# A change to a kernel

A Trainium2 kernel in raw Bass. Each change is traced through the code before it is run; then its result is given, and at the end why.

## The inputs

From the reference program:

~~~python
D_MODEL = 1024
BATCH = 1
SEQ = 256
DEPTH = 2
HEAD_DIM = 64
POOL_WIDTH = D_MODEL // 4
POOL_WINDOWS = (2, 4, 8, 16)
N_POOL_GROUPS = len(POOL_WINDOWS)
POOL_GC = POOL_WIDTH // N_POOL_GROUPS
ATTN_WIDTH = D_MODEL - POOL_WIDTH
N_ATTN_HEADS = ATTN_WIDTH // HEAD_DIM
DIL_PATTERNS = ((128, 1), (512, 4), (2048, 16))
HEADS_PER_PATTERN = N_ATTN_HEADS // len(DIL_PATTERNS)
ROT_DIM = HEAD_DIM // 4
ROPE_THETA = 500000.0
BLK = 128
D_FF = 4 * D_MODEL
PLE_DIM = 256
EPS = 1e-6
DEPTH_2 = 1
GRID_W = 64
CTX_LEN = 256
DN_HEADS = 4
DN_DK = 128
DN_DV = 128
DN_KEY = DN_HEADS * DN_DK
DN_VAL = DN_HEADS * DN_DV
DN_CONV = 3
CHUNK = 64
SC_WIDTH = 512
SC_CONV = 3
FN_GROUPS = 4
FN_GROUP_DIM = 128
FN_WIDTH = FN_GROUPS * FN_GROUP_DIM
N_BRANCH = 3
D_FF_2 = ((8 * D_MODEL // 3 + 255) // 256) * 256
IN_SIZES = (2 * DN_KEY + DN_VAL, DN_VAL, 4 * DN_HEADS, 3 * SC_WIDTH, FN_WIDTH)
N_IN = 2 * DN_KEY + DN_VAL + DN_VAL + 4 * DN_HEADS + 3 * SC_WIDTH + FN_WIDTH
def setup_inputs(seed=0):
    out = dict(first_inputs(seed))
    for name, value in second_inputs(seed + 1).items():
        if name != "x":
            out[name + "_2"] = value
    return out
def setup_inputs(seed=0):
    import zlib
    import numpy as np
    out = dict(_drawn_inputs(seed))
    spreads = {}
    factors = {'norm1': 4.89,
     'pool_scale': 5.317,
     'norm3': 200.0,
     'ctx_2': 34.408,
     'c_ctx_2': 52.512,
     'norm1_g_2': 6.743,
     'dn_onorm_g_2': 178.795,
     'b_gate_2': 8.0,
     'norm2_g_2': 64.0,
     'final_g_2': 28.112,
     'norm2': 7.203,
     'dn_a_log_2': 3.393,
     'dn_dt_bias_2': 3.375,
     'w_fn_out_2': 3.956}
    for name, (base, spread) in spreads.items():
        noise = np.random.default_rng([zlib.crc32(name.encode()), seed]).standard_normal(out[name].shape)
        drawn = base * np.exp(spread * noise) if base else spread * noise
        out[name] = jnp.asarray(drawn.astype(out[name].dtype))
    for name, factor in factors.items():
        out[name] = (out[name] * factor).astype(out[name].dtype)
    return out
~~~

## The kernel

This version passes the check below. Parts that the changes do not touch are left out, as marked.

~~~python
from contextlib import ExitStack
import numpy as np
import concourse.bass as bass
from concourse import mybir
F32 = mybir.dt.float32
F32R = mybir.dt.float32r
I32 = mybir.dt.int32
ALU = mybir.AluOpType
ACT = mybir.ActivationFunctionType
AX = mybir.AxisListType
P = 128
T = 256
TT = T // P
D = 1024
KT = D // P
DEPTH = 2
HEAD = 64
GROUPS = ((128, 1), (512, 4), (2048, 16))
HPG = 4
POOL_WINDOWS = (2, 4, 8, 16)
ROT = HEAD // 4
# ... lines 22 to 29 left out
QSCALE = HEAD ** -0.5
# ... lines 31 to 44 left out
LATE_MODS = 8
ROPE_MOVES = 16 * 4
def const_columns():
    at, out = 0, {}
# ... lines 49 to 58 left out
def const_tables():
# ... lines 60 to 68 left out
    half = ROT // 2
# ... lines 70 to 115 left out
    out, at = {}, DEPTH * LV
# ... lines 117 to 125 left out
FILL = {"ctx": dict(ba=1, norm=2, tok=1, T0=1, T1=1, T2=1, T3=1, P=1, x0=1, u1=1, u3=1, s0=1,
# ... lines 127 to 130 left out
LAT_EXTRA = {"P": [("mod", 16)], "x0": [("mod", 17), ("modr", 8)], "z1": [("modc", 8)],
             "z2": [("mod", 18)], "x2": [("mod", 19), ("modr", 9)], "t2": [("modc", 9)],
             "z3": [("mod", 20)], "x3": [("mod", 21), ("modr", 10)], "t3": [("modc", 10)],
             "z4": [("mod", 22)], "x4": [("mod", 23), ("modr", 11)], "t4": [("modc", 11)]}
# ... lines 135 to 140 left out
        self.full, self.free = full, free
# ... lines 142 to 155 left out
    def bank(self, name):
        return self.uses[name]
# ... lines 158 to 166 left out
def filler(part, step, between=None):
    left = dict(FILL[part])
    def fill(point, most=None):
        for entry in LAT_EXTRA.get(point, []) if between else []:
            between(*entry)
# ... lines 172 to 177 left out
def heads(b):
    return [HPG * g + 2 * b + i for g in range(3) for i in range(2)]
HEADS = heads(0) + heads(1)
CTX_LAYER = 1
# ... lines 182 to 208 stand in the diff
V_ORDER = [x for k, x in ATT[0] if k == "V"]
CAT_ORDER = [2 + x if k == "V" else 0 for k, x in ATT[0] if k in ("V", "pool")]
def up_at(j):
    return 14 + j if j < 2 else 13 + 2 * j
# ... lines 213 to 215 left out
class Stream:
    def __init__(self):
        self.chunks, self.at, self.split, self.direct = [], {}, {}, {}
    def add(self, name, src, n=CH, direct=False):
        self.at[name] = len(self.chunks)
        kind = self.direct if direct else self.split
        kind[name] = len(kind)
        self.chunks.append((name, src, n))
# ... lines 224 to 227 left out
    def piece(self, name, half):
        return (2 * self.split[name] + half) % PIECES
    def pieces(self, name, half=0):
        return 2 * self.split[name] + half + 1
# ... lines 232 to 235 left out
def two_blocks(nc, a, out):
    K, NK = const_columns()
    V, ROWS_A, NV = vec_columns()
    with ExitStack() as ctx:
        def sb(name, shape, dt=F32):
            return ctx.enter_context(nc.sbuf_tensor(name, shape, dt))
        sems = {}
        def S(name):
            if name not in sems:
                sems[name] = ctx.enter_context(nc.semaphore(name))
            return sems[name]
# ... lines 247 to 263 left out
        modc = sb("mod_cols", [P, 48, 2])
# ... lines 265 to 270 left out
        rstd_w = sb("rstd", [P, T + 4])
# ... lines 272 to 277 left out
        in_hi = [yhi[:, k, :] for k in range(4)] + all_hi[4:]
        in_lo = [ylo[:, k, :] for k in range(4)] + all_lo[4:]
        class Arena:
            def __init__(self, at=0):
                self.at = at
            def __call__(self, *shape):
# ... lines 284 to 289 left out
                elif len(shape) == 3:
# ... lines 291 to 321 left out
        banks = Banks([S(f"bank_full{b}") for b in range(8)], [S(f"bank_free{b}") for b in range(8)])
        block = ctx.enter_context(nc.Block())
        def k_all(w, c, n=256):
            return w[:, c:c + n].rearrange("(k p) n -> p k n", p=P)
# ... lines 326 to 330 left out
        ctx_src = [k_all(w_in2, c) for c in (K2, K2 + 256, V2, V2 + 256)]
        def layer_src(layer):
            w_in, w_out = a["w_in"][layer], a["w_out"][layer]
            w_up, w_down = a["w_up"][layer], a["w_down"][layer]
            src = []
# ... lines 336 to 342 stand in the diff
            src += up[0:2]
            for j in range(UPS):
                src += [down[j]] + up[j + 2:j + 3]
            src += [k_all(a["w_ple"][layer], 512 * c, 512) for c in range(2)]
            src += [k_all(a["w_gate"][layer], 256 * c) for c in range(4)]
            assert len(src) == LAYER_CHUNKS
            return src
        post_src = [k_all(w_in2, c) for c in (0, 256, K2, K2 + 256, V2, V2 + 256, Z2, Z2 + 256)]
        post_src += [k_all(w_in2, c + e) for c in (SB2, SC2, SX2, FN2) for e in (0, 256)]
        for b, name in ((2, "w_fn_out_2"), (1, "w_sc_out_2"), (0, "w_dn_out_2")):
            post_src += [k_all(a["w_gate_2"][0], D * b + 256 * c) for c in range(4)]
            post_src += [k_all(a[name][0], 512 * c, 512) for c in range(2)]
        post_src += [k_all(a["w_o_2"][0], 256 * c) for c in range(4)]
        ffn = []
        for j in range(FF2 // 256):
            ffn += [k_all(a["w_ffn_in_2"][0], 256 * j), k_all(a["w_ffn_in_2"][0], FF2 + 256 * j)]
# ... lines 359 to 363 left out
        def add_direct(entries):
            for kind, x in entries:
                if kind in ("mod", "ctx"):
# ... lines 367 to 374 stand in the diff
                if s == 11:
                    add_direct(direct[early:])
                st.add((layer, s), src[s], CH // 2 if s in (46, 47) else CH)
                add_direct(FFN_EXTRA[layer].get(s - 1, []))
        for layer in range(DEPTH):
            layer_stream(layer)
        for l, src in enumerate(post_src):
            st.add(("post", l), src)
            if l == LAST_FILL:
                add_direct(LAT_MODS)
        def chunk(layer, s):
            if s < LAYER_CHUNKS:
                return layer, s
            return (layer + 1, s - LAYER_CHUNKS) if layer + 1 < DEPTH else ("post", s - LAYER_CHUNKS)
        def split_hi(act, name, halves=(0, 1)):
            n = st.width(name)
            for half in halves:
                slot = st.piece(name, half)
                if half == 0:
                    act.wait_ge(landed[st.slot(name)], st.loads(name))
                v = st.pieces(name, half) - PIECES
                if v > 0:
                    act.wait_ge(pieces_done, v)
                nc.scalar.activation(whi[:, slot, 0:n], raw[:, st.slot(name), n * half:n * (half + 1)],
                                     ACT.Copy).then_inc(hi_ready, 1)
        def split_lo(dve, name, halves=(0, 1)):
            n = st.width(name)
            for half in halves:
                slot = st.piece(name, half)
                dve.wait_ge(hi_ready, st.pieces(name, half))
                nc.vector.tensor_tensor(wlo[:, slot, 0:n], raw[:, st.slot(name), n * half:n * (half + 1)],
                                        whi[:, slot, 0:n].bitcast(F32), ALU.subtract).then_inc(lo_ready, 1)
# ... lines 407 to 414 left out
        def project(pe, name, out_tile, kts, act_hi, act_lo, wait_act=None, first=True, last=True):
            n = st.width(name)
            kp = max(kts // 2, 1)
            ms = n // kp // P
            for half in range(2):
                slot = st.piece(name, half)
                pe.wait_ge(lo_ready, st.pieces(name, half))
                for m in range(ms):
                    bank, c = out_tile(m)
                    o = ps[bank][:, c:c + T]
                    for k in range(kp):
                        f = half * kp + k
                        if wait_act and m == 0:
                            wait_act(f)
                        at = k * ms * P + m * P
                        mm = three(pe, o, whi[:, slot, at:at + P], wlo[:, slot, at:at + P],
                                   act_hi[f], act_lo[f],
                                   start=first and half == 0 and k == 0 and c == 0,
                                   stop=last and half == 1 and k == kp - 1)
                mm.then_inc(pieces_done, 1)
        def project_rows(pe, name, first_bank, hi, lo, first, last, half_way):
            for half in range(2):
                slot = st.piece(name, half)
                pe.wait_ge(lo_ready, st.pieces(name, half))
                for n in range(2):
                    w = slice(512 * n, 512 * (n + 1))
                    for t in range(TT):
                        tok = slice(P * t, P * (t + 1))
                        mm = three(pe, ps[first_bank + 2 * n + t][:, :], hi[half][:, tok], lo[half][:, tok],
                                   whi[:, slot, w], wlo[:, slot, w], start=first and half == 0,
                                   stop=last and half == 1)
                    if last and half == 1 and n == 0:
# ... lines 447 to 456 left out
        def project_whole(pe, name, bank, act):
            pe.wait_ge(landed[st.slot(name)], st.loads(name))
            for m in range(2):
                for k in range(KT):
                    at = 256 * k + P * m
# ... lines 462 to 469 stand in the diff
                    o = ps[bank][:, T * t:T * (t + 1)]
                    for k in range(4):
                        f = 4 * half + k
                        mm = three(pe, o, in_hi[f][:, P * t:P * (t + 1)], in_lo[f][:, P * t:P * (t + 1)],
                                   whi[:, slot, 256 * k:256 * (k + 1)], wlo[:, slot, 256 * k:256 * (k + 1)],
                                   start=half == 0 and k == 0 and t == 0, stop=half == 1 and k == 3)
                mm.then_inc(pieces_done, 1)
        def wide(v, n):
            return v.unsqueeze(1).broadcast_to([P, n, T])
# ... lines 479 to 484 left out
        def pair(b):
            return ps[b][:, :].rearrange("p (m t) -> p m t", m=2)
# ... lines 487 to 565 left out
        def pe_delta(pe, part, d_, take, fill):
            lat = part == "lat"
            told = lambda name, n: (S("dn_" + name), n + (CTX_TOLD[name] if lat else 0))
            C = lambda use: banks.claim(pe, f"{part}_{use}", take())
# ... lines 570 to 1012 left out
        L = Arena()
# ... lines 1014 to 1024 left out
        mx, sm, nb, dm, ex, wl, fac = (stat[:, i, :].rearrange("p (g b i q) -> p g b i q", g=3, b=2, i=2)
# ... lines 1026 to 1029 left out
        PADW = 16
        win = [L(2, PADW + T) for _ in range(5)]
# ... lines 1032 to 1047 left out
        early = Arena(after_tables)
# ... lines 1049 to 1079 left out
        def _(pe):
            full = banks.filled
            tr = lambda o, x: nc.tensor.transpose(o, x, ident)
            def mod_columns(j):
                b = banks.bank(f"mod{j}")
                pe.wait_ge(S("mod_copied"), j + 1)
                for i in range(4):
                    mm = tr(ps[b][:, P * i:P * (i + 1)], rows_of(j)[:, P * i:P * (i + 1)])
                full(mm, b)
            def mod_chunk(i, take):
                j, r = i // 2, i % 2
                if r == 0:
                    banks.claim(pe, f"mod{j}", take())
                b = banks.bank(f"mod{j}")
                name = ("mod", i)
                if i == 0:
                    pe.wait_ge(S("small_tables"), 1)
                pe.wait_ge(landed[st.slot(name)], st.loads(name))
                for k in range(4):
                    mm = nc.tensor.matmul(ps[b][32 * k:32 * (k + 1), :], mod_cond[:, 4 * r + k, :],
                                          raw[:, st.slot(name), 512 * k:512 * (k + 1)], start=r == 0, stop=r == 1,
                                          skip_group_check=True)
                mm.then_inc(direct_done, 1)
# ... lines 1103 to 1110 left out
            def features_first(pair_names, src, arrived):
                for c in range(4):
                    arrived(c)
                    b = pair_names(c)
                    for i in range(2):
                        for t in range(TT):
                            at = P * (2 * c + i)
                            mm = tr(ps[b][:, T * i + P * t:T * i + P * (t + 1)], src[:, t, at:at + P])
# ... lines 1119 to 1132 left out
            for layer in range(DEPTH):
                W = lambda use: banks.wait_full(pe, (layer, use))
                low, high = ring([0, 1, 2, 3]), ring([4, 5, 6, 7] if layer else [6, 7, 4, 5])
                CL = lambda use: banks.claim(pe, (layer, use), low())
                C = lambda use: banks.claim(pe, (layer, use), high())
# ... lines 1138 to 1147 left out
                def scores(n):
                    for hd in HEADS[4 * n:4 * n + 4]:
                        wait("qk_ready", 2 * (hd // HPG) + 2, 6)
                        b = CL(f"s{hd}")
                        lo, m = HEAD * (hd % 2), hd // 2
                        qh, kh = q_r[lo:lo + HEAD, m, :], k_r[lo:lo + HEAD, m, :]
                        nc.tensor.matmul(ps[b][:, 0:P], qh[:, 0:P], kh[:, 0:P], start=True, stop=True)
                        full(nc.tensor.matmul(ps[b][:, P:P + T], qh[:, P:T], kh, start=True, stop=True), b)
                for s in range(6):
                    b = C(f"qk{s}")
                    project(pe, (layer, s), lambda m: (b, T * m), KT, in_hi, in_lo,
                            (lambda f: wait("n1_act", f + 1, KT)) if s == 0 else None)
                    if s == 0:
                        wait("side_landed", 16 * 3, 16 * 3)
                        b = CL("p")
                        for k in range(2):
                            for t in range(TT):
                                mm = tr(ps[b][:, T * k + P * t:T * k + P * (t + 1)], p_tok[:, t, P * k:P * (k + 1)])
                        full(mm, b)
                    elif s == 1:
                        ssq("ssq1", 1, CL("ssq1"))
# ... lines 1169 to 1188 stand in the diff
                        full(tr(ps[b][:, 2 * P:3 * P], e[:, 2 * P:3 * P]), b)
                    elif kind == "V":
                        n = V_ORDER.index(x)
                        wait("probT_ready", 2 * n + 2, 12)
                        wait("v_ready", x // 2 + 1, 3)
                        b = CL(f"pv{x}")
                        for i in range(2):
                            hd = 2 * x + i
                            pt = probT[:, T_ORDER.index(hd) % 4, :]
                            vh = v_t[:, :, HEAD * hd:HEAD * (hd + 1)]
                            o = ps[b][HEAD * i:HEAD * (i + 1), :]
                            nc.tensor.matmul(o[:, 0:T], vh[:, 0, :], pt[:, 0:T], start=True, stop=False,
                                             skip_group_check=True)
# ... lines 1202 to 1211 stand in the diff
                        for i in range(2):
# ... lines 1213 to 1222 stand in the diff
                        project_whole(pe, ("ctx", x), banks.claim(pe, f"ctx_c{x}", high()), hc)
                    elif kind == "ba":
                        ctx_beta_alpha(low)
                def cat_ready(f):
# ... lines 1227 to 1229 left out
                def step():
                    s = todo.pop(0)
                    kind, j = KIND.get(s, ("out", s - 10))
                    if kind == "out":
                        b = C(f"out{j}")
                        project(pe, (layer, s), lambda m: (b, T * m), KT, all_hi, all_lo,
                                cat_ready if j == 0 else None)
                    elif kind == "up":
                        b = C(f"up{j}")
                        project(pe, (layer, s), lambda m: (b, T * m), KT, all_hi, all_lo,
                                (lambda f: wait("n2_act", f + 1, KT)) if j == 0 else None)
                        if j == SSQ2_AT:
                            ssq("ssq2", 2, C("ssq2"))
# ... lines 1243 to 1249 left out
                    for kind, x in FFN_EXTRA[layer].get(s, []):
                        if kind == "mod":
                            mod_chunk(x, high)
                        elif kind == "modc":
                            mod_columns(x)
                if layer == CTX_LAYER:
                    pe_delta(pe, "ctx", D_CTX, high, filler("ctx", step))
# ... lines 1257 to 1259 left out
                for c in range(2):
                    for i in range(2):
                        banks.claim(pe, (layer, f"ple{2 * c + i}"), 4 + 2 * c + i)
                    project(pe, (layer, 46 + c), lambda m: (4 + 2 * c + m // 2, T * (m % 2)), 2, tiles(phi, 0, 2), tiles(plo, 0, 2))
# ... lines 1264 to 1267 left out
                for c in range(4):
# ... lines 1269 to 1271 left out
                    project(pe, (layer, 48 + c), lambda m: (b, T * m), KT, all_hi, all_lo,
                            (lambda f: wait("n3_act", f + 1, KT)) if c == 0 else None)
            take = ring(range(8))
            C = lambda use: banks.claim(pe, use, take())
            def sum_tiles(b, src, signal, before, per):
                for k in range(KT):
                    if k % per == 0:
                        pe.wait_ge(S(signal), before + k // per + 1)
                    mm = nc.tensor.matmul(ps[b][:, 0:T], ones, src[:, k, :], start=k == 0, stop=k == KT - 1)
# ... lines 1281 to 1350 left out
            high = ring([4, 5, 6, 7])
# ... lines 1352 to 1367 left out
            for half in range(2):
                for t in range(TT):
                    c = 2 * half + t
                    pe.wait_ge(S("y_cols"), 4 * (half + 1))
# ... lines 1372 to 1376 left out
        def _(act):
            full = lambda use: banks.wait_full(act, use)
            free = lambda ins, b: ins.then_inc(banks.free[b], 1)
            def mod_copy(j):
                act.wait_ge(direct_done, st.direct["mod", 2 * j + 1] + 1)
                nc.scalar.activation(rows_of(j), ps[banks.bank(f"mod{j}")][:, :], ACT.Copy).then_inc(S("mod_copied"), 1)
# ... lines 1383 to 1413 left out
            act.dma_start(w_ba[:, :, :], k_all(w_in2, BA2, 16)).then_inc(S("w_ba_landed"), 16)
# ... lines 1415 to 1422 left out
            for layer in range(DEPTH):
# ... lines 1424 to 1426 left out
                done = lambda s: act.wait_ge(pieces_done, st.pieces((layer, s), 1))
# ... lines 1428 to 1449 left out
                if layer:
                    split_hi(act, chunk(layer, 1))
                if layer == CTX_LAYER:
# ... lines 1453 to 1455 left out
                nc.scalar.activation(phi[:, :, :], pair(b), ACT.Copy).then_inc(S("p_hi"), 1)
                for s in range(6):
                    if s:
                        split_hi(act, chunk(layer, s + 1))
                    done(s)
                    if s == 1:
# ... lines 1462 to 1465 left out
                        free(nc.scalar.activation(rstd_w[:, :], ps[b][:, 0:T + 4], ACT.Ln, scale=1.0 / D, bias=eps_col), b)
                        act.drain()
                        nc.scalar.activation(rstd_w[:, :], rstd_w[:, :], ACT.Exp, scale=-0.5).then_inc(S("rstd_1"), 1)
# ... lines 1469 to 1471 left out
                    if layer == CTX_LAYER:
                        ctx_rows(s)
                    free(nc.scalar.activation(z_raw[s % 2], pair(bank(f"qk{s}")), ACT.Copy), bank(f"qk{s}"))
                    act.drain().then_inc(S("z_raw"), 1)
                if layer == CTX_LAYER:
                    for c in range(4):
                        b = W(f"ctx{c}")
# ... lines 1479 to 1481 left out
                        for m in range(2):
                            k = 2 * c + m
                            ins = nc.scalar.activation(hc[:, k, :], ps[b][:, T * m:T * (m + 1)], ACT.Identity,
                                                       scale=gains[:, 1, k:k + 1], bias=modc[:, k, 1:2])
# ... lines 1486 to 1492 stand in the diff
                                                   ACT.Copy, scale=rstd_w[:, T + 2 * t:T + 2 * t + 1])
                    free(ins, b)
                    act.drain().then_inc(S("v_ready"), 1)
# ... lines 1496 to 1502 stand in the diff
                            nc.scalar.activation(e, e, ACT.Exp, scale=QSCALE, bias=nb[:, g, batch, i, t:t + 1],
                                                 accum_out=sm[:, g, batch, i, t:t + 1])
                        if n % 6 == 5:
                            wait("top_ready", batch + 1, 2)
# ... lines 1507 to 1520 stand in the diff
                        if i >= 4:
                            W(f"pv{V_ORDER[(i - 4) // 2]}")
# ... lines 1523 to 1538 stand in the diff
                            at = layer * LV + 24 + i
# ... lines 1540 to 1554 stand in the diff
                    nc.scalar.activation(kv, kv, ACT.Silu).then_inc(S("silu"), 1)
                    ln_exp_tables()
                todo = list(range(10, 46))
                def step():
                    s = todo.pop(0)
                    kind, j = KIND.get(s, ("out", s - 10))
                    if kind == "out":
                        if j < 3:
                            split_hi(act, chunk(layer, 12 + j))
                        else:
                            done(13)
                            norm_hi("n2", KT, lambda k: wait("h2_ready", k // 2 + 1, 4) if k % 2 == 0 else None)
                        return
                    split_hi(act, chunk(layer, s + 1))
                    if kind == "up":
                        done(s)
                        b = bank(f"up{j}")
                        free(nc.scalar.activation(relu[j % 2], pair(b), ACT.Relu), b)
# ... lines 1573 to 1583 left out
                    for kind, x in FFN_EXTRA[layer].get(s, []):
                        if kind == "modr":
                            mod_copy(x)
                if layer == CTX_LAYER:
                    act_delta(act, "ctx", D_CTX, filler("ctx", step))
                while todo:
                    step()
                split_hi(act, chunk(layer, 47))
                wait("inv_ms", 1, 1)
                for n in range(2):
                    if n == 0:
                        wait("down_half", 1, 1)
                    else:
                        done(45)
                    free(nc.scalar.activation(down_rows[2 * n], ps[2 * n][:, :], ACT.Copy, scale=inv_ms[:, 0:1]), 2 * n)
                    act.drain().then_inc(S("down_act"), 1)
                split_hi(act, chunk(layer, 48))
                for c in range(4):
                    norm_hi("n3", 2 * KT, lambda k: wait("h3_ready", k // 2 + 1, 4) if k % 2 == 0 else None,
                            range(2 * c, 2 * c + 2))
                    if c == 1:
                        split_hi(act, chunk(layer, 49))
                square_tiles()
                def next_input(c):
                    if layer + 1 < DEPTH:
                        if c == 2:
                            done(51)
                        norm_hi("n1", LV, lambda k: wait("h1_ready", k // 2 + 1, 4) if k % 2 == 0 else None,
                                range(2 * c, 2 * c + 2), in_hi)
# ... lines 1613 to 1629 left out
            done = lambda l: act.wait_ge(pieces_done, st.pieces(("post", l), 1))
            nxt = lambda l: split_hi(act, ("post", l + 1)) if ("post", l + 1) in st.split else None
            rms(W("norm1"), T, 1.0 / D, rstd[:, :], bias=col("eps2")).then_inc(S("post_rstd"), 1)
            for k in range(KT):
                act.wait_ge(S("mt"), k + 1)
                nc.scalar.activation(xhi[:, k, :], mt[:, k, :], ACT.Identity,
                                     bias=modc[:, k, 0:1]).then_inc(S("mt_hi"), 1)
# ... lines 1637 to 1691 left out
            for c in range(2):
                b = W(f"fpos{c}")
                nc.scalar.activation(yhi[:, 2 * c:2 * c + 2, :], pair(b), ACT.Copy).then_inc(S("branch_hi"), 1)
            for n, br in enumerate((2, 1, 0)):
                for c in range(4):
# ... lines 1697 to 1708 left out
                    if n and c == 0:
                        src = (sc_y, o_n)[n - 1]
# ... lines 1711 to 1726 left out
            for k in range(KT):
                act.wait_ge(S("mt"), KT + k + 1)
                nc.scalar.activation(xhi[:, k, :], mt[:, k, :], ACT.Identity,
                                     bias=modc[:, 24 + k, 0:1]).then_inc(S("mt_hi"), 1)
# ... lines 1731 to 1767 left out
        def _(dve):
# ... lines 1769 to 1804 left out
            def mod_sum(j):
                b = full(f"mod{j}")
                bm = vec[:, V["b_mod_2"] + 4 * j:V["b_mod_2"] + 4 * j + 4].unsqueeze(2).broadcast_to([P, 4, 2])
                parts = ps[b][:, :].rearrange("p (m k j) -> p m j k", m=4, k=4)[:, :, 0:2, :]
                free(v.tensor_reduce(modc[:, 4 * j:4 * j + 4, :], parts, AX.X, ALU.add), b)
                dve.drain()
                v.tensor_tensor(modc[:, 4 * j:4 * j + 4, :], modc[:, 4 * j:4 * j + 4, :], bm, ALU.add)
                if j == 3:
                    dve.drain()
                    gain_of(0, "norm1_g_2", 8, 0)
                    gain_of(1, "norm1_g_2", 8, 1)
                    dve.drain().then_inc(S("mod_early"), 1)
                if j == 9:
                    dve.drain()
                    gain_of(2, "norm2_g_2", 32, 0)
                if j == 3:
                    fn = vec[:, V["final_norm"]:V["final_norm"] + KT]
                    v.tensor_tensor(final_g[:, 0, :], fn, gains[:, 0, :], ALU.mult)
                    v.tensor_tensor(final_g[:, 1, :], fn, fn, ALU.mult)
                    dve.drain()
                    v.tensor_scalar(final_g[:, 1, :], final_g[:, 1, :], EPS, None, ALU.add)
# ... lines 1826 to 1835 left out
            for k in range(KT):
# ... lines 1837 to 1839 left out
                v.scalar_tensor_tensor(in_lo[k], ps[b][:, T * (k % 2):T * (k % 2 + 1)], vec[:, k:k + 1],
                                       in_hi[k].bitcast(F32), ALU.mult, ALU.subtract).then_inc(S("n1_act"), 1)
                if k == 3:
                    split_lo(dve, (0, 0), (0,))
            split_lo(dve, (0, 0), (1,))
            for layer in range(DEPTH):
# ... lines 1846 to 1848 left out
                done = lambda s: dve.wait_ge(pieces_done, st.pieces((layer, s), 1))
# ... lines 1850 to 1863 left out
                split_lo(dve, chunk(layer, 1))
# ... lines 1865 to 1867 left out
                free(v.tensor_tensor(plo[:, :, :], pair(b), phi[:, :, :].bitcast(F32), ALU.subtract), b)
                dve.drain().then_inc(S("p_act"), 1)
                def rotated(s):
                    dve.wait_ge(S(f"z_turned{s % 2}"), ROPE_MOVES * (layer * 3 + s // 2 + 1))
                    v.tensor_tensor(z_sin[s % 2], z_sin[s % 2], wide(tab_s, 2), ALU.mult)
                    dve.drain()
                    wait("z_cos", s + 1, 6)
                    dst = (k_r, q_r)[s % 2][:, 2 * (s // 2):2 * (s // 2) + 2, :]
                    v.tensor_tensor(dst, z_sin[s % 2], z_cos[s % 2], ALU.add).then_inc(S("qk_ready"), 1)
                def maxima(first, last):
                    for n in range(first, last):
                        hd = HEADS[n]
                        b = W(f"s{hd}")
                        g, batch, i = hd // HPG, n // 6, hd % 2
                        mask = col("mask", 384 * g, 384)
                        v.tensor_tensor(prob[:, hd, 0:P], ps[b][:, 0:P], mask[:, 0:P], ALU.add)
                        ins = v.tensor_tensor_reduce(prob[:, hd, P:384], ps[b][:, P:384], mask[:, P:384], 1.0, -3e38,
                                                     ALU.add, ALU.max, mx[:, g, batch, i, 1:2])
# ... lines 1886 to 1894 stand in the diff
                    flat = lambda x, g: x[:, g, batch].rearrange("p i q -> p (i q)")
                    v.tensor_tensor(top[:, batch], flat(mx, 0), flat(mx, 1), ALU.max)
                    dve.drain()
                    v.tensor_tensor(top[:, batch], top[:, batch], flat(mx, 2), ALU.max)
                    dve.drain()
                    for g in range(3):
                        v.tensor_tensor(flat(dm, g), flat(mx, g), top[:, batch], ALU.subtract)
                    dve.drain().then_inc(S("top_ready"), 1)
                def weights(batch):
                    flat = lambda x, g: x[:, g, batch].rearrange("p i q -> p (i q)")
                    wait("exp_ready", batch + 1, 2)
                    for g in range(3):
                        v.tensor_tensor(flat(wl, g), flat(ex, g), flat(sm, g), ALU.mult)
                    dve.drain()
                    v.tensor_tensor(tot[:, batch], flat(wl, 0), flat(wl, 1), ALU.add)
                    dve.drain()
                    v.tensor_tensor(tot[:, batch], tot[:, batch], flat(wl, 2), ALU.add)
                    dve.drain()
                    v.reciprocal(rtot[:, batch], tot[:, batch])
                    dve.drain()
                    for g in range(3):
                        v.tensor_tensor(flat(fac, g), flat(ex, g), rtot[:, batch], ALU.mult)
                    dve.drain()
                    for hd in heads(batch):
                        g, i = hd // HPG, hd % 2
                        for t in range(TT):
                            e = prob[:, hd, P * t:P * t + P * (t + 1)]
                            ins = v.tensor_scalar(e, e, fac[:, g, batch, i, t:t + 1], None, ALU.mult)
                        ins.then_inc(S("prob_ready"), 1)
                for s in range(1, 6):
                    split_lo(dve, chunk(layer, s + 1))
                    if s == 1:
# ... lines 1927 to 1931 left out
                            dve.wait_ge(S("small_tables"), 1)
                            v.tensor_scalar(neg_a[:, :], neg_a[:, :], -1.0, None, ALU.mult)
                        v.tensor_tensor(tab_c, rope_c[:, :], rstd_w[:, 0:T], ALU.mult)
# ... lines 1935 to 1960 stand in the diff
                        conv_sides(dve, D_CTX.sil, b, 4 + 2 * x, T).then_inc(banks.free[b], 1)
# ... lines 1962 to 1971 stand in the diff
                        b = bank(f"pv{x}")
                        free(v.tensor_tensor(xlo[:, 2 + x, :], ps[b][:, 0:T], xhi[:, 2 + x, :].bitcast(F32),
                                             ALU.subtract), b)
                    else:
                        b = bank("pool")
                        for i in range(2):
                            ins = v.scalar_tensor_tensor(xlo[:, i, :], ps[b][:, T * i:T * (i + 1)], gain(24 + i),
                                                         xhi[:, i, :].bitcast(F32), ALU.mult, ALU.subtract)
# ... lines 1980 to 1988 stand in the diff
                    kind, j = KIND.get(s, ("out", s - 10))
                    if kind == "out":
                        if j:
                            split_lo(dve, chunk(layer, 11 + j))
                        done(s)
                        b = bank(f"out{j}")
                        hc_ = h[:, 2 * j:2 * j + 2, :]
                        free(v.tensor_tensor(hc_, hc_, pair(b), ALU.add), b)
# ... lines 1997 to 2000 left out
                    split_lo(dve, chunk(layer, s + 1))
# ... lines 2002 to 2010 left out
                    for kind, x in FFN_EXTRA[layer].get(s, []):
                        if kind == "modc":
                            mod_sum(x)
                if layer == CTX_LAYER:
                    dve_delta(dve, "ctx", D_CTX, filler("ctx", step))
                while todo:
                    step()
                split_lo(dve, chunk(layer, 47))
                wait("inv_ms", 1, 1)
                for n in range(2):
                    if n == 0:
                        wait("down_half", 1, 1)
                    else:
                        done(45)
# ... lines 2025 to 2027 left out
                for c in range(4):
                    b = W(f"h3{c}")
                    hc_ = h[:, 2 * c:2 * c + 2, :]
                    free(v.tensor_tensor(hc_, hc_, pair(b), ALU.add), b)
                    dve.drain().then_inc(S("h3_ready"), 1)
                    if c == 1:
                        split_lo(dve, chunk(layer, 48))
# ... lines 2035 to 2037 left out
                split_lo(dve, chunk(layer, 49))
                wait("rstd_3", 1, 1)
                def gate_in(c):
                    done(48 + c)
                    b = bank(f"gate{c}")
                    free(v.tensor_tensor(update[c], pair(b), wide(rstd[:, :], 2), ALU.mult), b)
# ... lines 2044 to 2067 left out
            done = lambda l: dve.wait_ge(pieces_done, st.pieces(("post", l), 1))
# ... lines 2069 to 2132 left out
            for n in range(3):
                for c in range(4):
                    nxt(l)
                    if n and c == 0:
                        src = (sc_y, o_n)[n - 1]
# ... lines 2138 to 2213 left out
        def _(pool):
# ... lines 2215 to 2222 left out
            for layer in range(DEPTH):
                pool.wait_ge(S("tab_ready"), layer + 1)
                for s in range(6):
# ... lines 2226 to 2228 left out
                    g.tensor_tensor(z_cos[s % 2], z_raw[s % 2], wide(tab_c, 2), ALU.mult).then_inc(S("z_cos"), 1)
                pool.wait_ge(S("tables"), 16)
                pool.wait_ge(S("u_ready"), layer + 1)
# ... lines 2232 to 2249 left out
        def _(sp):
            def slot_free(n):
# ... lines 2252 to 2256 left out
                else:
                    sp.wait_ge(direct_done, st.direct[before] + 1)
            def load(n):
                name, src, size = st.chunks[n]
                slot_free(n)
                dst = raw[:, n % RAW, 0:size].rearrange("p (k n) -> p k n", k=src.shape[1])
                sp.dma_start(dst, src).then_inc(landed[n % RAW], 16)
# ... lines 2264 to 2266 left out
            def turn_halves(layer, s):
# ... lines 2268 to 2270 left out
                half = ROT // 2
                for i in range(2):
                    for to, of in ((0, half), (half, 0)):
                        to, of = HEAD * i + to, HEAD * i + of
                        sp.dma_start(z_sin[s % 2][to:to + half], z_raw[s % 2][of:of + half]).then_inc(
# ... lines 2276 to 2314 left out
~~~

## The check

Each version is built for the chip and then run in the instruction-level simulator with its race detector on. The run must end, and the outputs must be finite and agree with the reference within bounds. A version can fail by a data race, a semaphore race, a deadlock, NaN or inf, wrong values, a read of memory that it has not written, or a refusal by the build. The simulator fills memory that was never written with NaN and refuses most reads of bytes that still belong to an earlier tile. The race detector takes semaphore waits and drains, with what follows from them, as order. Queue order serves between TensorE's matmuls and transposes, except in the row-tile case below; on another engine it does not order a compute instruction's write after an earlier compute instruction's read, whatever the distance. It also counts as data races, when nothing orders them, two engines on one PSUM bank and 32-partition quadrant, reads included; two matmuls from different row tiles of one tiling mode into one bank and quadrant; and two Pool instructions in which different Q7 cores both read or both write the same 16 partitions, the cores being counted from each operand's start partition. A wait on an engine's compute instruction covers its earlier compute instructions. Most reads of SBUF or PSUM bytes last written under another tensor's name are refused, padding included.

## Change 1, to the kernel above

~~~diff
--- before.py
+++ after.py
@@ -182,27 +182,25 @@
 def attention_order(layer):
     pairs = [(b, g) for b in range(2) for g in range(3)]
     extra = ATT_EXTRA[layer]
-    out = [("v2", 0)]
+    out = []
     for i, (b, g) in enumerate(pairs):
         out += [("T", HPG * g + 2 * b), ("T", HPG * g + 2 * b + 1)]
-        if i == 0:
-            out.append(("v2", 1))
-        else:
+        if i:
             out.append(("V", 2 * pairs[i - 1][1] + pairs[i - 1][0]))
-        if i == 5:
+        if i == 3:
             out.append(("pool", 0))
         out += extra.get(i, [])
     return out + [("V", 2 * g + b)] + extra.get("V", [])
 def mod(*chunks):
     return [("mod", i) for i in chunks]
 ATT_EXTRA = (
-    {1: mod(0, 1), 2: [("modr", 0)] + mod(2, 3), 3: [("modc", 0)], 4: [("modr", 1)], 5: [("modc", 1)]},
+    {},
     {1: [("ctx", 0)], 2: [("ctx", 1)], 3: [("conv", 0), ("ctx", 2)], 4: [("conv", 1), ("ctx", 3)], 5: [("conv", 2)],
      "V": [("conv", 3), ("ba", 0)]})
 FFN_EXTRA = ({}, {})
-for j in range(2, LATE_MODS):
+for j in range(LATE_MODS):
     for at, entry in ((0, ("mod", 2 * j)), (1, ("mod", 2 * j + 1)), (1, ("modr", j)), (2, ("modc", j))):
-        FFN_EXTRA[0].setdefault(15 + 3 * (j - 2) + at, []).append(entry)
+        FFN_EXTRA[0].setdefault(15 + 3 * j + at, []).append(entry)
 LAT_MODS = mod(*range(2 * LATE_MODS, 2 * MOD_PAIRS))
 ATT = [attention_order(layer) for layer in range(DEPTH)]
 T_ORDER = [x for k, x in ATT[0] if k == "T"]
@@ -336,7 +334,7 @@
             for g in range(3):
                 src += [k_all(w_in, 256 + 768 + 256 * g), k_all(w_in, 256 + 256 * g)]
             v0, v1, v2 = (k_all(w_in, 256 + 1536 + 256 * g) for g in range(3))
-            src += [v0, v1, k_all(w_in, 0), v2]
+            src += [k_all(w_in, 0), v0, v1, v2]
             src += [k_all(w_out, 256 * c) for c in range(4)]
             up = [k_all(w_up, 256 * j) for j in range(UPS)]
             down = [k_rows(w_down, 256 * j) for j in range(UPS)]
@@ -367,8 +365,8 @@
                     st.add((kind, x), (mod_src if kind == "mod" else ctx_src)[x], direct=True)
         def layer_stream(layer):
             src = layer_src(layer)
-            direct = [e for e in ATT[layer] if e[0] in ("mod", "ctx")]
-            early = 4 if layer == 0 else 3
+            direct = [e for e in ATT[layer] if e[0] == "ctx"]
+            early = 3
             for s in range(LAYER_CHUNKS):
                 if s == 10:
                     add_direct(direct[:early])
@@ -462,8 +460,8 @@
                     mm = nc.tensor.matmul(ps[bank][:, T * m:T * (m + 1)], raw[:, st.slot(name), at:at + P], act[:, k, :],
                                           start=k == 0, stop=k == KT - 1)
             mm.then_inc(direct_done, 1)
-        def project_tokens(pe, name, bank, halves=(0, 1)):
-            for half in halves:
+        def project_tokens(pe, name, bank):
+            for half in range(2):
                 slot = st.piece(name, half)
                 pe.wait_ge(lo_ready, st.pieces(name, half))
                 for t in range(TT):
@@ -1169,20 +1167,25 @@
                     if s == 4 and layer == CTX_LAYER:
                         features_first(lambda c: CL(f"ctx{c}"), in_tok,
                                        lambda c: pe.wait_ge(S("ctx_scaled"), 1) if c == 0 else None)
+                if layer != CTX_LAYER:
+                    scores(0)
+                b = C("u")
+                project(pe, (layer, 6), lambda m: (b, T * m), KT, in_hi, in_lo)
+                scores(0 if layer == CTX_LAYER else 1)
                 b = C("v0")
-                project_tokens(pe, (layer, 6), b)
-                scores(0)
+                project_tokens(pe, (layer, 7), b)
+                scores(1 if layer == CTX_LAYER else 2)
                 b = C("v1")
-                project_tokens(pe, (layer, 7), b)
-                scores(1)
-                b = C("u")
-                project(pe, (layer, 8), lambda m: (b, T * m), KT, in_hi, in_lo)
-                scores(2)
+                project_tokens(pe, (layer, 8), b)
+                if layer == CTX_LAYER:
+                    scores(2)
+                b = C("v2")
+                project_tokens(pe, (layer, 9), b)
                 for kind, x in ATT[layer]:
                     if kind == "T":
                         i = T_ORDER.index(x)
                         wait("prob_ready", i + 1, 12)
-                        b = C(f"pT{x}") if i < 2 else CL(f"pT{x}")
+                        b = C(f"pT{x}")
                         e = prob[:, x, :]
                         tr(ps[b][:, 0:P], e[:, 0:P])
                         tr(ps[b][:, P:2 * P], e[:, P:2 * P])
@@ -1202,10 +1205,6 @@
                             mm = nc.tensor.matmul(o[:, P:T], vh[:, 1, :], pt[:, T:T + P], start=False, stop=True,
                                                   skip_group_check=True)
                         full(mm, b)
-                    elif kind == "v2":
-                        if x == 0:
-                            C("v2")
-                        project_tokens(pe, (layer, 9), banks.bank((layer, "v2")), (x,))
                     elif kind == "pool":
                         wait("pool_y", 1, 1)
                         b = CL("pool")
@@ -1213,10 +1212,6 @@
                             mm = nc.tensor.matmul(ps[b][:, T * i:T * (i + 1)], pool_w[:, i, :],
                                                   win[0][:, i, PADW:], start=True, stop=True)
                         full(mm, b)
-                    elif kind == "mod":
-                        mod_chunk(x, high)
-                    elif kind == "modc":
-                        mod_columns(x)
                     elif kind == "ctx":
                         if x == 0:
                             pe.wait_ge(S("hc_ready"), 4)
@@ -1486,7 +1481,7 @@
                         free(ins, b)
                         act.drain().then_inc(S("hc_ready"), 1)
                 def values(c):
-                    done((6, 7, 9)[c])
+                    done(7 + c)
                     b = bank(f"v{c}")
                     for t in range(TT):
                         ins = nc.scalar.activation(v_t[:, t, 256 * c:256 * (c + 1)], ps[b][:, T * t:T * (t + 1)],
@@ -1496,7 +1491,8 @@
                 def exps(first, last):
                     for n in range(first, last):
                         hd = HEADS[n]
-                        wait("max_ready", n + 1, 12)
+                        if n % 2 == 0:
+                            wait("max_ready", n // 2 + 1, 6)
                         g, batch, i = hd // HPG, n // 6, hd % 2
                         for t in range(TT):
                             e = prob[:, hd, P * t:P * t + P * (t + 1)]
@@ -1507,14 +1503,15 @@
                             nc.scalar.activation(ex[:, :, batch], dm[:, :, batch], ACT.Exp, scale=QSCALE)
                             act.drain().then_inc(S("exp_ready"), 1)
                 split_hi(act, chunk(layer, 7))
+                split_hi(act, chunk(layer, 8))
+                exps(0, 6)
                 values(0)
-                split_hi(act, chunk(layer, 8))
-                exps(0, 4)
+                split_hi(act, chunk(layer, 9))
+                exps(6, 8)
                 values(1)
-                split_hi(act, chunk(layer, 9))
-                exps(4, 8)
-                if layer == CTX_LAYER:
-                    split_hi(act, chunk(layer, 10))
+                split_hi(act, chunk(layer, 10))
+                exps(8, 12)
+                values(2)
                 for kind, x in ATT[layer]:
                     if kind == "T":
                         i = T_ORDER.index(x)
@@ -1523,16 +1520,11 @@
                         b = W(f"pT{x}")
                         free(nc.scalar.activation(probT[:, i % 4, :], ps[b][:, 0:384], ACT.Copy), b)
                         act.drain().then_inc(S("probT_ready"), 1)
-                        if layer != CTX_LAYER and i == 9:
-                            split_hi(act, chunk(layer, 10), (0,))
-                        if layer == CTX_LAYER and i == 5:
+                        if i == (9 if layer == CTX_LAYER else 5):
                             split_hi(act, chunk(layer, 11))
                     elif kind == "V":
                         b = W(f"pv{x}")
                         nc.scalar.activation(xhi[:, 2 + x, :], ps[b][:, 0:T], ACT.Copy).then_inc(S("cat_hi"), 1)
-                    elif kind == "v2" and x == 1:
-                        exps(8, 12)
-                        values(2)
                     elif kind == "pool":
                         b = W("pool")
                         for i in range(2):
@@ -1540,15 +1532,10 @@
                             ins = nc.scalar.activation(xhi[:, i, :], ps[b][:, T * i:T * (i + 1)], ACT.Copy,
                                                        scale=vec[:, at:at + 1])
                         ins.then_inc(S("cat_hi"), 1)
-                    elif kind == "modr":
-                        mod_copy(x)
                     elif kind == "conv":
                         act.wait_ge(direct_done, st.direct["ctx", x] + 1)
                         b = banks.bank(f"ctx_c{x}")
                         conv_middle(D_CTX.sil, b, 4 + 2 * x).then_inc(S("conv1"), 1)
-                if layer != CTX_LAYER:
-                    split_hi(act, chunk(layer, 10), (1,))
-                    split_hi(act, chunk(layer, 11))
                 if layer == CTX_LAYER:
                     act.wait_ge(S("conv"), 4)
                     kv = D_CTX.sil[:, 4:12, :]
@@ -1886,9 +1873,10 @@
                         dve.drain()
                         v.tensor_reduce(mx[:, g, batch, i, 0:1], prob[:, hd, 0:P], AX.X, ALU.max)
                         free(ins, b)
-                        dve.drain()
-                        v.tensor_scalar(nb[:, g, batch, i, :], mx[:, g, batch, i, :], -QSCALE, None,
-                                        ALU.mult).then_inc(S("max_ready"), 1)
+                        if i == 1:
+                            dve.drain()
+                            v.tensor_scalar(nb[:, g, batch], mx[:, g, batch], -QSCALE, None,
+                                            ALU.mult).then_inc(S("max_ready"), 1)
                         if n % 6 == 5:
                             greatest(batch)
                 def greatest(batch):
@@ -1935,26 +1923,35 @@
                         v.tensor_tensor(tab_s, rope_s[:, :], rstd_w[:, 0:T], ALU.mult)
                         dve.drain().then_inc(S("tab_ready"), 1)
                     rotated(s - 1)
-                split_lo(dve, chunk(layer, 7))
-                rotated(5)
-                split_lo(dve, chunk(layer, 8))
+                def windows():
+                    done(6)
+                    b = bank("u")
+                    free(v.tensor_tensor(win[0][:, :, PADW:], pair(b), wide(rstd_w[:, 0:T], 2), ALU.mult), b)
+                    dve.drain().then_inc(S("u_ready"), 1)
                 dve.wait_ge(S("tables"), 16)
-                maxima(0, 4)
-                split_lo(dve, chunk(layer, 9))
-                maxima(4, 8)
-                weights(0)
+                if layer == CTX_LAYER:
+                    split_lo(dve, chunk(layer, 7))
+                    rotated(5)
+                    windows()
+                    maxima(0, 4)
+                    split_lo(dve, chunk(layer, 8))
+                    maxima(4, 8)
+                    split_lo(dve, chunk(layer, 9))
+                    weights(0)
+                else:
+                    maxima(0, 4)
+                    split_lo(dve, chunk(layer, 7))
+                    windows()
+                    rotated(5)
+                    maxima(4, 8)
+                    split_lo(dve, chunk(layer, 8))
+                    weights(0)
+                    split_lo(dve, chunk(layer, 9))
                 maxima(8, 12)
-                done(8)
-                b = bank("u")
-                free(v.tensor_tensor(win[0][:, :, PADW:], pair(b), wide(rstd_w[:, 0:T], 2), ALU.mult), b)
-                dve.drain().then_inc(S("u_ready"), 1)
                 weights(1)
-                if layer == CTX_LAYER:
-                    split_lo(dve, chunk(layer, 10))
+                split_lo(dve, chunk(layer, 10))
                 n = 0
                 for kind, x in ATT[layer]:
-                    if kind == "modc":
-                        mod_sum(x)
                     if kind == "conv":
                         b = banks.bank(f"ctx_c{x}")
                         dve.wait_ge(S("conv1"), x + 1)
@@ -1962,10 +1959,8 @@
                         dve.drain().then_inc(S("conv"), 1)
                     if kind not in ("V", "pool"):
                         continue
-                    if n == 3 and layer == CTX_LAYER:
+                    if n == (5 if layer == CTX_LAYER else 3):
                         split_lo(dve, chunk(layer, 11))
-                    if n == 5 and layer != CTX_LAYER:
-                        split_lo(dve, chunk(layer, 10), (0,))
                     n += 1
                     wait("cat_hi", n, 7)
                     if kind == "V":
@@ -1980,9 +1975,6 @@
                         free(ins, b)
                     dve.drain().then_inc(S("cat_act"), 1)
                 dve.drain().then_inc(S("side_free"), 1)
-                if layer != CTX_LAYER:
-                    split_lo(dve, chunk(layer, 10), (1,))
-                    split_lo(dve, chunk(layer, 11))
                 todo = list(range(10, 46))
                 def step():
                     s = todo.pop(0)
~~~

### Trace

1. The hunks in order.
 - `attention_order`: drops the `v2` entries, puts `pool` at i == 3. `ATT_EXTRA[0]` is emptied; mods 0 to 7 go to `FFN_EXTRA[0]` at 15+3j.
 - `layer_src`: chunk 6 is u, chunks 7, 8, 9 are v0, v1, v2.
 - `layer_stream`: direct entries are ctx only, `early = 3`.
 - `project_tokens`: always two halves.
 - PE: scores interleave differently by layer; every `pT` is claimed with `C` (high ring), none with `CL`; the v2, mod and modc branches go.
 - ACT: `values` waits `done(7 + c)`; `exps` waits `max_ready` per pair; splits move.
 - DVE: `nb` once per pair; `windows()` earlier; splits move.

2. Chunk names. `project(pe, (layer, 6), ...)` for u meets `k_all(w_in, 0)`; `project_tokens` on 7, 8, 9 meets v0, v1, v2. `windows()` waits `done(6)` and `values(c)` waits `done(7 + c)`. The indices agree.

3. Could the pairwise maximum give ACT an unwritten bias? HEADS is 0,1,4,5,8,9,2,3,6,7,10,11. At n=0, i=0: mx is written and `max_ready` is not signalled. At n=1, i=1: `dve.drain()`, then `nb[:, g, batch]` from `mx[:, g, batch]`, both [P,2,2], covering i=0 and i=1, and `max_ready` becomes 1. ACT at n=0 waits for 1; at n=6 for 4; at n=10 for 6. Six increments per layer match `wait(..., 6)`. `greatest` follows the drain at n=5 and n=11. The bias and the `prob` rows are ordered by this increment.

4. Does layer 0 stall in its score phase? PE `scores(0)` needs `qk_ready` 4, and `rotated(0)` to `rotated(4)` give 5. DVE then runs `maxima(0,4)`, lo 7, `windows`, `rotated(5)`, `maxima(4,8)`. PE has u before `scores(1)`, which needs 6 and gets it from `rotated(5)`. ACT `exps(0,6)` needs `max_ready` 3, given inside `maxima(4,8)`. That gives `exp_ready` 1 for `weights(0)`. `values(0)` needs chunk 7, whose lo halves are already made. hi 9 comes before lo 9; `maxima(8,12)` needs `scores(2)`, issued after v0. `exps(8,12)` follows. PIECES is not printed, so exact piece counts cannot be formed, but no circular wait shows in the printed order.

5. Layer 1 score phase. PE: u, scores(0), v0, scores(1), v1, scores(2), v2. DVE: lo 7, `rotated(5)`, `windows`, `maxima(0,4)`, lo 8, `maxima(4,8)`, lo 9, `weights(0)`, `maxima(8,12)`. ACT: hi 7, hi 8, `exps(0,6)`, `values(0)`, hi 9. DVE's wait for hi 9 comes after `maxima(4,8)`, which is all that `exps(0,6)` needs. This also advances.

6. The mods. For j=0 the entries are at steps 15, 16, 17; for j=3 at 24, 25, 26; for j=7 at 36, 37, 38. `todo` runs 10 to 45, so all are met, in the same order on PE, ACT and DVE. `mod_sum(3)` signals `mod_early` in layer 0, before the context columns of layer 1. Direct numbering starts with mods 0 to 15, then ctx, in PE order. Density per step is that of the old j=2 to 7. The storage behind `rows_of` is left out.

7. `pool` moves. Both `ATT` lists carry it at i == 3, so `CAT_ORDER` built from layer 0 suits layer 1. PE waits `pool_y`, whose producer waits `u_ready`, now signalled earlier. Closed.

8. The high ring in attention, layer 0: v2 is freed by `values(2)`, and the twelve `pT` are each freed by ACT's copy. No long-lived holder stands between them, so the ring turns.

9. The high ring in layer 1: does a `pT` meet a bank that a context use holds? The entries are T0 T1 | T2 T3 V ctx0 | T4 T5 V ctx1 | T6 T7 V pool conv0 ctx2 | and so on, with Tn meaning the n-th in `T_ORDER`. The ring is [4,5,6,7]. qk0 to qk5 take 4,5,6,7,4,5; u 6; v0 7; v1 4; v2 5. Then T0 6, T1 7, T2 4, T3 5, ctx_c0 6, T4 7, T5 4, ctx_c1 5, T6 6. V and pool take from `CL`. T6 is the fourth claim after ctx_c0 on a four-bank ring, so it meets ctx_c0's bank whatever the phase.

10. Who frees ctx_c0's bank? PE takes it by `banks.claim(pe, f"ctx_c{x}", high())`. The printed release is DVE's `conv_sides(dve, D_CTX.sil, b, 4 + 2 * x, T).then_inc(banks.free[b], 1)`, at entry conv0. DVE first does `dve.wait_ge(S("conv1"), x + 1)`. That increment is ACT's `conv_middle(...)`, also at entry conv0. ACT walks the same list, so before conv0 it does `b = W(f"pT{x}")` for T6 and T7.

11. The cycle. PE at T6 has to claim bank 6, waiting for ctx_c0's free. DVE's free waits for ACT's conv1. ACT's conv0 waits behind its T6 entry for pT of T6 to be full. PE fills that only after the claim. DVE also waits for `cat_hi` of the i=3 V, which PE issues after T6. Is there another way out? `claim` itself is not printed, but a claim that did not wait would let PE write over a bank DVE has yet to read; the paired `banks.free` increments exist for this wait. Before the change T2 and later came from the low ring, so T0, T1, ctx_c0 to ctx_c3 were the only high claims in this phase, and ctx_c0 was not met by a `pT`. The change puts two T claims between consecutive ctx claims.

12. Weighing. Splits, scores, maxima, chunk names and mods close on printed lines. The layer 1 cycle through bank 6 among PE, ACT and DVE does not depend on timing and comes after a layer 0 in which nothing printed fails. The forecast is that PE stops at the seventh transpose of layer 1 and the run ends in a deadlock.

Verdict before the run: it deadlocks (chance of passing: 7 in 100).

### Result

The version deadlocked.

~~~text
DeadlockException: Deadlock detected!
simulate(): machine quiescent with 20 timeline(s) still parked — deadlock:
  core 0 I-10511: parked on SemWait { wait: SyncWait { sync_type: semaphore, id: 114, ant_name: Some("bank_full6"), wait_mode: sem_ge_imm, wait_value: Some(9), wait_reg: None }, receive_overhead_ns: 8 }
  core 0 I-12717: parked on SemWait { wait: SyncWait { sync_type: semaphore, id: 196, ant_name: Some("cat_hi"), wait_mode: sem_ge_imm, wait_value: Some(10), wait_reg: None }, receive_overhead_ns: 7 }
  core 0 I-14295: parked on SemWait { wait: SyncWait { sync_type: semaphore, id: 151, ant_name: Some("dn_g"), wait_mode: sem_ge_imm, wait_value: Some(1), wait_reg: None }, receive_overhead_ns: 35 }
[cut]
~~~

## Trying a fix

Steps 9 to 11 found this fault. `cat_hi` at 10 is layer 0's seven plus layer 1's third, and the `bank_full6` wait suits T6, although its count of 9 rests on left-out lines. The message is cut. The cure keeps layer 1's later `pT` off the high ring.

~~~diff
--- before.py
+++ after.py
@@ -1186,5 +1186,5 @@
                         i = T_ORDER.index(x)
                         wait("prob_ready", i + 1, 12)
-                        b = C(f"pT{x}")
+                        b = CL(f"pT{x}") if layer == CTX_LAYER and i >= 2 else C(f"pT{x}")
                         e = prob[:, x, :]
                         tr(ps[b][:, 0:P], e[:, 0:P])
~~~

Layer 1's high claims become T0 on 6, T1 on 7 and `ctx_c0` to `ctx_c3` on 4, 5, 6, 7, so none meets a held context bank. On the low ring the moved `pool` is met by T10, and DVE frees it before conv0; the last V meets a V that is freed before conv1. Layer 0 keeps the banks it ran with. The remaining risk is a race or a stall in the left-out context part. Chance of passing: 84 in 100.

The patched version passed the check.

The run confirms that the cycle among PE, ACT and DVE is gone and that no second fault stood behind it in the simulator; the patched version was not run on a chip. The patch cures the fault. It gives up the high ring for ten of layer 1's twelve transposes, as before the change, and keeps the rest of the change. That `claim` waits for the last free still rests on left-out lines.

## Why change 1 failed

The deciding rule is that a claim waits for its bank's last free, so that free must not wait, directly or through other engines, for anything that the claiming engine issues after the claim. Here DVE's free of `ctx_c0` stands behind three such waits: `cat_hi` at 10, where the message shows it parked, `cat_hi` at 11 for the pool entry, and then `conv1`, which ACT gives only after T6's bank is full. The body of `claim` is left out; the rule is read from the paired `banks.free` increments and borne out by the two runs. Before the change, `if i < 2 else CL(...)` protected these lines. A chip would hang too: the Trainium skill's "Debugging Trainium Hangs" names unsatisfiable semaphore waits as a cause.

The trace in hindsight. The forecast was right, and by the right cause. Steps 9 to 11 decided it.

Step 11 has one false statement: "T0, T1, ctx_c0 to ctx_c3 were the only high claims in this phase". The old list also began with `("v2", 0)`, whose branch ran `C("v2")`, so there were seven such claims. The conclusion that no later `pT` met `ctx_c0` stands.

Step 4 left PIECES unresolved and step 11 inferred what `claim` does, because the lines that define them are left out. The runs show that layer 0 and the layer 1 score phase advance, and the patched version keeps the reordering of both.

To carry over. When a change moves claims onto a bank ring shared with longer-lived holders, count from each holder to the claim that meets its bank again, and check that the holder's release does not wait, directly or through other engines, for anything that the claiming engine issues after that claim.
